# A change to a kernel

A Trainium2 kernel in Tile. Each change is traced through the code before it is run; then its result is given, and at the end why.

## The inputs

From the reference program:

~~~python
D_MODEL = 1024
BATCH = 1
SEQ = 1024
DEPTH = 2
DEC_BATCH = 8
DEC_SEQ = 4
PAST_LEN = 8192
PAGE_SIZE = 128
N_META = 16
N_EVEN = (DEPTH + 1) // 2
N_ODD = DEPTH // 2
H_A = 4
DK_A = 128
DV_A = 128
H_B = 4
DK_B = 64
DV_B = 128
GLA_RANK = 16
GLA_TAU = 16.0
LA_CHUNK = 32
D_INNER = 2 * D_MODEL
HEAD_P = 64
H_C = D_INNER // HEAD_P
D_STATE = 128
N_GROUPS = 4
D_CONV = 4
CONV_DIM = D_INNER + 2 * N_GROUPS * D_STATE
SSD_CHUNK = 64
D_FF = -(-8 * D_MODEL // (3 * 256)) * 256
EPS = 1e-6
IN_EVEN = 2 * H_A * DK_A + 2 * H_A * DV_A + 2 * H_B * DK_B + 2 * H_B * DV_B + GLA_RANK
OUT_EVEN = H_A * DV_A + H_B * DV_B
IN_ODD = D_INNER + CONV_DIM + H_C
kernel_name = 'hybrid_hgrn2_gla_mamba2_step'
~~~

The reference program's inputs, by name, type and shape:

~~~text
x_prompt: float32 [1, 1024, 1024]
x_sample: float32 [8, 4, 1024]
state_hgrn: float32 [1, 8, 4, 128, 128]
state_gla: float32 [1, 8, 4, 64, 128]
state_ssm: float32 [1, 8, 32, 64, 128]
state_conv: float32 [1, 8, 3, 3072]
meta_tokens: float32 [16, 1024]
hgrn_gamma: float32 [3, 512]
norm_mix_pre: float32 [2, 1024]
norm_mix_post: float32 [2, 1024]
norm_ffn_pre: float32 [2, 1024]
norm_ffn_post: float32 [2, 1024]
ev_w_in: float32 [1, 1024, 3600]
ev_w_alpha_up: float32 [1, 16, 256]
ev_b_alpha: float32 [1, 256]
ev_norm_a: float32 [1, 128]
ev_norm_b: float32 [1, 128]
ev_w_out: float32 [1, 1024, 1024]
od_w_in: float32 [1, 1024, 5152]
od_conv_w: float32 [1, 4, 3072]
od_conv_b: float32 [1, 3072]
od_dt_bias: float32 [1, 32]
od_a_log: float32 [1, 32]
od_d_skip: float32 [1, 32]
od_norm: float32 [1, 2048]
od_w_out: float32 [1, 2048, 1024]
ffn_w_gate: float32 [2, 1024, 2816]
ffn_w_up: float32 [2, 1024, 2816]
ffn_w_down: float32 [2, 2816, 1024]
~~~

## The kernel

This version passes the check below. Parts that the changes do not touch are left out, as marked.

~~~python
from contextlib import ExitStack
import numpy as np
import concourse.bass as bass
import concourse.bacc as bacc
import concourse.tile as tile
from concourse import mybir
from concourse.bass_utils import run_bass_kernel_spmd
F32 = mybir.dt.float32
F32R = mybir.dt.float32r
AF = mybir.ActivationFunctionType
ALU = mybir.AluOpType
PSUM = bass.MemoryType.PSUM
DRAM = bass.MemoryType.DRAM
P = 128
T = 1072
KD = 8
BLKS = ((0, 304), (304, 384), (688, 384))
EPS = 1e-6
FFT = 22
STRIPS = 25
STRIP = 1072
class Weights:
    def __init__(self, core, seq):
        self.core, self.seq = core, seq
        self.pos, self.done = 0, 0
        self.ready = {}
        self.reserve = 0
        self.raw = {}
        self.rpos = 0
    def _load(self):
        c = self.core
        r = c.raw_p.tile([P, 1024], F32, tag="raw", name="raw")
        c.nc.sync.dma_start(out=r, in_=self.seq[self.rpos])
        self.raw[self.rpos] = r
        self.rpos += 1
    def pump(self, limit):
        c = self.core
        while self.done < len(self.seq) and self.done - self.pos < limit and len(c.free) >= 2 + self.reserve:
# ... lines 39 to 41 left out
            hi, lo = c.strip(F32R, "wh"), c.strip(F32R, "wl")
            c.nc.scalar.activation(out=hi.t[:, :1024], in_=r, func=AF.Copy)
            c.nc.vector.tensor_tensor(out=lo.t[:, :1024], in0=r, in1=hi.t[:, :1024].bitcast(F32), op=ALU.subtract)
            self.ready[self.done] = (hi, lo)
            self.done += 1
            if self.rpos < len(self.seq) and self.rpos <= self.done:
                self._load()
    def take(self, n):
        out = []
        for _ in range(n):
            if self.pos not in self.ready:
                self.pos_need()
            out.append(self.ready.pop(self.pos))
            self.pos += 1
        return out
    def pos_need(self):
        while len(self.core.free) < 2:
            self.core.D.force()
        keep, self.reserve = self.reserve, 0
        self.pump(1)
        self.reserve = keep
class Strip:
    def __init__(self, core, i, dt, name):
        self.i = i
        self.t = core.arena.tile([P, STRIP], dt, tag=f"s{i}", name=name)
class Core:
    def __init__(self, ctx, tc, I, O):
        self.tc, self.nc = tc, tc.nc
        self.I, self.O = I, O
        E = ctx.enter_context
        self.const = E(tc.tile_pool(name="const", bufs=1))
        self.arena = E(tc.tile_pool(name="arena", bufs=1))
        self.raw_p = E(tc.tile_pool(name="rawp", bufs=2))
        self.tmp_p = E(tc.tile_pool(name="tmp", bufs=10))
        self.ev = E(tc.tile_pool(name="ev", bufs=2))
        self.ps_p = E(tc.tile_pool(name="ps", bufs=1, space=PSUM))
        self.dram = E(tc.tile_pool(name="dram", bufs=1, space=DRAM))
        self.free = list(range(STRIPS))
        self.xh = self.const.tile([P, KD, T], F32R, name="xh")
        self.xl = self.const.tile([P, KD, T], F32R, name="xl")
        self.ones = self.const.tile([P, P], F32, name="ones")
        self.nc.gpsimd.memset(self.ones, 1.0 / 1024)
        self.eps = self.const.tile([P, 1], F32, name="eps")
        self.nc.gpsimd.memset(self.eps, EPS)
        self.nw = self.load_const("nw", [P, 8, KD])
        self.ident = self.load_const("ident", [P, P])
        self.mask_c = self.load_const("mask_c", [P, P], mybir.dt.int32)
        self.mask_f = self.load_const("mask_f", [P, P], mybir.dt.int32)
        self.mask_s = self.load_const("mask_s", [48, 48], mybir.dt.int32)
        self.onehot = self.load_const("onehot", [48, 8])
        self.oh = self.dram.tile([P, 16, T], F32, name="oh")
        self.ol = self.dram.tile([P, 16, T], F32, name="ol")
        self.psn = 0
    def load_const(self, name, shape, dt=F32):
        t = self.const.tile(shape, dt, name="c_" + name)
        self.nc.sync.dma_start(out=t, in_=self.I[name])
        return t
    def strip(self, dt, name):
        while not self.free:
            self.D.force()
        i = self.free.pop(0)
        return Strip(self, i, dt, name)
    def drop(self, *ss):
        for s in ss:
            self.free.append(s.i)
    def tmp(self, n=384, dt=F32):
        t = self.tmp_p.tile([P, 384], dt, tag="t", name="t")
        return t[:, :n]
    def ps(self, n=512):
        tags = ["mm0", "mm1", "mm2", "kt", "sc", "a0", "a1", "o"][:self.nps]
        tag = tags[self.psn % len(tags)]
        self.psn += 1
        return self.ps_p.tile([P, 512], F32, tag=tag, name="ps")[:, :n]
    nps = 8
    def mm3(self, out, w, x, first, last):
        nc = self.nc
        (wh, wl), (xh, xl) = w, x
        nc.tensor.matmul(out, lhsT=wh, rhs=xh, start=first, stop=False)
        nc.tensor.matmul(out, lhsT=wl, rhs=xh, start=False, stop=False)
        nc.tensor.matmul(out, lhsT=wh, rhs=xl, start=False, stop=last)
    def proj(self, unit, b):
        c0, n = BLKS[b]
        ps = self.ps(n)
        hi, lo = unit
        for k in range(KD):
            s = slice(k * P, (k + 1) * P)
            self.mm3(ps, (hi.t[:, s], lo.t[:, s]),
                     (self.xh[:, k, c0:c0 + n], self.xl[:, k, c0:c0 + n]), k == 0, k == KD - 1)
        return ps
    def split(self, src, hi, lo):
        self.nc.scalar.activation(out=hi, in_=src, func=AF.Copy)
        self.nc.vector.tensor_tensor(out=lo, in0=src, in1=hi.bitcast(F32), op=ALU.subtract)
    def rstd(self, ss, n, inv=None):
        nc = self.nc
        mean = self.ps(n)
        nc.tensor.matmul(mean, lhsT=self.ones if inv is None else inv, rhs=ss, start=True, stop=True)
        r0, u = self.tmp(n), self.tmp(n)
        nc.scalar.activation(out=u, in_=mean, func=AF.Ln, bias=self.eps)
        nc.scalar.activation(out=r0, in_=u, func=AF.Exp, scale=-0.5)
        nc.scalar.activation(out=u, in_=r0, func=AF.Square)
        nc.vector.scalar_tensor_tensor(out=u, in0=mean, scalar=EPS, in1=u, op0=ALU.add, op1=ALU.mult)
        nc.vector.tensor_scalar(out=u, in0=u, scalar1=-0.5, scalar2=1.5, op0=ALU.mult, op1=ALU.add)
        nc.vector.tensor_tensor(out=r0, in0=u, in1=r0, op=ALU.mult)
        return r0
    def sumsq(self, acc, c0, n):
        nc = self.nc
        ss = self.tmp(n)
        nc.scalar.activation(out=ss, in_=acc[0].t[:, c0:c0 + n], func=AF.Square)
        for k in range(1, KD):
            sq = self.tmp(n)
            nc.scalar.activation(out=sq, in_=acc[k].t[:, c0:c0 + n], func=AF.Square)
            nc.vector.tensor_tensor(out=ss, in0=ss, in1=sq, op=ALU.add)
            yield
        self.ss = ss
    def prenorm(self, acc, b, w):
        nc = self.nc
        c0, n = BLKS[b]
        yield from self.sumsq(acc, c0, n)
        r = self.rstd(self.ss, n)
        yield
        for k in range(KD):
            xn = self.tmp(n)
            nc.vector.scalar_tensor_tensor(out=xn, in0=acc[k].t[:, c0:c0 + n], scalar=self.nw[:, w, k:k + 1],
                                           in1=r, op0=ALU.mult, op1=ALU.mult)
            self.split(xn, self.xh[:, k, c0:c0 + n], self.xl[:, k, c0:c0 + n])
            yield
    def postnorm(self, acc, b, w, src, dst):
        nc = self.nc
        c0, n = BLKS[b]
        yield from self.sumsq(acc, c0, n)
        r = self.rstd(self.ss, n)
        yield
        for k in range(KD):
            x = self.tmp(n)
            nc.sync.dma_start(out=x, in_=src[:, k, c0:c0 + n])
            a = acc[k].t[:, c0:c0 + n]
# ... lines 178 to 182 left out
    def ffn_gu(self, units, hid, b):
        nc = self.nc
        self.D.need(("xn", b))
        c0, n = BLKS[b]
        for i in range(2):
            pg = self.proj(units[2 * i], b)
            yield
            pu = self.proj(units[2 * i + 1], b)
            sg = self.tmp(n)
            nc.scalar.activation(out=sg, in_=pg, func=AF.Silu)
            hd = self.tmp(n)
            nc.vector.tensor_tensor(out=hd, in0=sg, in1=pu, op=ALU.mult)
            self.split(hd, hid[2 * i].t[:, c0:c0 + n], hid[2 * i + 1].t[:, c0:c0 + n])
            yield
    def kblock(self, units, src, acc, b, first):
        nc = self.nc
        c0, n = BLKS[b]
        for m in range(KD):
# ... lines 201 to 207 left out
            if first:
                nc.scalar.activation(out=a, in_=ps, func=AF.Copy)
            else:
                nc.vector.tensor_tensor(out=a, in0=a, in1=ps, op=ALU.add)
            yield
    def ffn(self, W, side):
        acc = None
        hid = [self.strip(F32R, f"hid{i}") for i in range(4)]
        ng = FFT // 2
        for g in range(ng):
            lead = 2 if g + 1 < ng else 0
            gu = W.take(4)
            if g + 1 < ng:
# ... lines 221 to 235 left out
                for u in dn:
                    self.drop(*u)
            else:
                dn = W.take(2)
                for b in range(3):
# ... lines 241 to 246 left out
                W.pump(4)
    def spill(self, kt, b, src):
        c0, n = BLKS[b]
        hi, lo = self.tmp(n, F32R), self.tmp(n, F32R)
        self.split(src, hi, lo)
        self.nc.sync.dma_start(out=self.oh[:, kt, c0:c0 + n], in_=hi.bitcast(F32))
        self.nc.sync.dma_start(out=self.ol[:, kt, c0:c0 + n], in_=lo.bitcast(F32))
    def fetch(self, k0, b):
        c0, n = BLKS[b]
        for h in range(0, KD, 4):
            for dst, src in ((self.xh, self.oh), (self.xl, self.ol)):
                self.nc.sync.dma_start(out=dst[:, h:h + 4, c0:c0 + n].bitcast(F32), in_=src[:, k0 + h:k0 + h + 4, c0:c0 + n])
    def even_setup(self):
        nc, I = self.nc, self.I
        self.rm = self.strip(F32, "rm")
        nc.sync.dma_start(out=self.rm.t, in_=I["rm_even"])
        self.small = self.ev.tile
        gam = self.ev.tile([P, 3, 4], F32, name="gam", bufs=1)
        nc.sync.dma_start(out=gam, in_=I["gam"])
        mx = self.ev.tile([P, 4], F32, name="gmx", bufs=1)
        nc.vector.tensor_tensor(out=mx, in0=gam[:, 0, :], in1=gam[:, 1, :], op=ALU.max)
        nc.vector.tensor_tensor(out=mx, in0=mx, in1=gam[:, 2, :], op=ALU.max)
        nc.vector.tensor_tensor(out=gam, in0=gam, in1=mx.unsqueeze(1).to_broadcast([P, 3, 4]), op=ALU.subtract)
        nc.scalar.activation(out=gam, in_=gam, func=AF.Exp)
        sm = self.ev.tile([P, 4], F32, name="gsm", bufs=1)
        nc.vector.tensor_tensor(out=sm, in0=gam[:, 0, :], in1=gam[:, 1, :], op=ALU.add)
        nc.vector.tensor_tensor(out=sm, in0=sm, in1=gam[:, 2, :], op=ALU.add)
        nc.vector.reciprocal(out=sm, in_=sm)
        self.lb = self.ev.tile([P, 4], F32, name="lb", bufs=1)
        self.oml = self.ev.tile([P, 4], F32, name="oml", bufs=1)
        nc.vector.tensor_tensor(out=self.lb, in0=gam[:, 0, :], in1=sm, op=ALU.mult)
        nc.vector.tensor_scalar(out=self.oml, in0=self.lb, scalar1=-1.0, scalar2=1.0, op0=ALU.mult, op1=ALU.add)
        self.balpha = self.ev.tile([P, 2], F32, name="balpha", bufs=1)
        nc.sync.dma_start(out=self.balpha, in_=I["balpha"])
        self.wup = self.ev.tile([16, 256], F32, name="wup", bufs=1)
        nc.sync.dma_start(out=self.wup, in_=I["wup"])
        self.hnorm = self.ev.tile([P, 2], F32, name="hnorm", bufs=1)
        nc.sync.dma_start(out=self.hnorm, in_=I["hnorm"])
        self.inv128 = self.ev.tile([P, P], F32, name="inv128", bufs=1)
        nc.gpsimd.memset(self.inv128, 1.0 / 128)
        self.m0 = self.ev.tile([48, 2, 48], F32, name="m0", bufs=1)
        nc.gpsimd.memset(self.m0, 0.0)
        self.mring = self.strip(F32, "mring")
        nc.gpsimd.memset(self.mring.t[:, :768], 0.0)
        self.wa = self.strip(F32, "wa")
        self.wc = self.strip(F32, "wc")
        self.mi = self.ki = self.si = self.oi = 0
    def even_units(self):
        I = self.I
        u = lambda n, a, b: [I[n][j] for j in range(a, b)]
        s = u("ev_f", 0, 2) + u("ev_v", 0, 2) + u("ev_q", 0, 2)
        s += u("ev_f", 2, 4) + u("ev_v", 2, 4) + u("ev_q", 2, 4)
        s += u("ev_g", 0, 2) + u("ev_al", 0, 1) + u("ev_kb", 0, 1) + u("ev_vb", 0, 2) + u("ev_qb", 0, 1)
        s += u("ev_g", 2, 4) + u("ev_kb", 1, 2) + u("ev_vb", 2, 4) + u("ev_qb", 1, 2)
        s += u("ev_gb", 0, 4) + u("ev_out", 0, 8)
        return s
    def new_pair(self, i):
        pr = type("Pair", (), {})()
        pr.i, pr.gla = i, i >= 2
        pr.nk = 1 if pr.gla else 2
        pr.E, pr.K, pr.q, pr.v = [], [], [], []
        pr.d1 = self.ev.tile([P, pr.nk, 17], F32, name="d1")
        pr.d2 = self.ev.tile([P, pr.nk, 17], F32, name="d2")
        pr.es = self.ev.tile([P, pr.nk, 17], F32, name="es")
        pr.ess = self.ev.tile([P, pr.nk, 8], F32, name="ess")
        pr.scale = 1.0 / 16 if pr.gla else 1.0
        self.nc.gpsimd.memset(pr.d1, 0.0)
        return pr
    def decay(self, pr, i, b):
        nc = self.nc
        c0, n = BLKS[b]
        E = pr.E[i].t[:, c0:c0 + n]
        nc.vector.tensor_tensor_scan(out=E, data0=self.rm.t[:, c0:c0 + n], data1=E, initial=0.0,
                                     op0=ALU.mult, op1=ALU.add)
        p0 = 48 if b == 0 else 0
        nch = (n - p0) // 64
        ch = (c0 + p0 - 48) // 64
        view = E[:, p0:].rearrange("p (c j) -> p c j", j=64)
        d1 = pr.d1[:, i, ch:ch + nch]
        nc.vector.tensor_copy(out=d1, in_=view[:, :, 31])
        nc.vector.tensor_tensor(out=view, in0=view, in1=d1.unsqueeze(2).to_broadcast([P, nch, 64]), op=ALU.subtract)
        nc.vector.tensor_copy(out=pr.d2[:, i, 1 + ch:1 + ch + nch], in_=view[:, :, 63])
        if b == 0:
            nc.vector.tensor_copy(out=pr.d2[:, i, 0:1], in_=E[:, 47:48])
            nc.scalar.activation(out=pr.ess[:, i, :], in_=E[:, 3:32:4], func=AF.Exp, scale=pr.scale)
        if b == 2:
            nc.vector.tensor_tensor(out=pr.es[:, i, :], in0=pr.d1[:, i, :], in1=pr.d2[:, i, :], op=ALU.add)
            nc.scalar.activation(out=pr.es[:, i, :], in_=pr.es[:, i, :], func=AF.Exp, scale=pr.scale)
        K = pr.K[i].t[:, c0:c0 + n]
        if pr.gla:
            nc.scalar.activation(out=K, in_=E, func=AF.Exp, scale=-pr.scale)
        else:
            t = self.tmp(n)
            nc.scalar.activation(out=t, in_=E, func=AF.Exp, scale=-1.0)
            h = 2 * pr.i + i
            nc.vector.scalar_tensor_tensor(out=K, in0=K, scalar=self.oml[:, h:h + 1], in1=t, op0=ALU.mult, op1=ALU.mult)
        nc.scalar.activation(out=E, in_=E, func=AF.Exp, scale=pr.scale)
    def ev_f(self, pr, i, b, ps):
        nc = self.nc
        c0, n = BLKS[b]
        if b == 0:
            pr.E.append(self.strip(F32, "E"))
            pr.K.append(self.strip(F32, "K"))
            pr.q.append(pr.E[i])
        h = 2 * pr.i + i
        E, K = pr.E[i].t[:, c0:c0 + n], pr.K[i].t[:, c0:c0 + n]
        nc.scalar.activation(out=E, in_=ps, func=AF.Sigmoid)
        nc.scalar.activation(out=K, in_=ps, func=AF.Sigmoid, scale=-1.0)
        nc.scalar.activation(out=E, in_=E, func=AF.Ln, scale=self.oml[:, h:h + 1], bias=self.lb[:, h:h + 1])
        self.decay(pr, i, b)
    def ev_alow(self, b, ps):
        c0, n = BLKS[b]
        if b == 0:
            self.alow = self.strip(F32, "alow")
        self.nc.scalar.activation(out=self.alow.t[:16, c0:c0 + n], in_=ps[:16], func=AF.Copy)
    def ev_alpha(self, pr, b):
        nc = self.nc
        c0, n = BLKS[b]
        if b == 0:
            pr.E.append(self.strip(F32, "E"))
            pr.K.append(self.strip(F32, "K"))
        j = pr.i - 2
        ps = self.ps(n)
        nc.tensor.matmul(ps, lhsT=self.wup[:, j * P:(j + 1) * P], rhs=self.alow.t[:16, c0:c0 + n], start=True, stop=True)
        u, a = self.tmp(n), self.tmp(n)
        nc.vector.tensor_scalar(out=u, in0=ps, scalar1=self.balpha[:, j:j + 1], scalar2=None, op0=ALU.add)
        nc.vector.scalar_tensor_tensor(out=a, in0=u, scalar=-1.0, in1=u, op0=ALU.mult, op1=ALU.min)
        nc.scalar.activation(out=a, in_=a, func=AF.Exp)
        nc.scalar.activation(out=a, in_=a, func=AF.Ln, bias=1.0)
        nc.vector.scalar_tensor_tensor(out=pr.E[0].t[:, c0:c0 + n], in0=u, scalar=0.0, in1=a,
                                       op0=ALU.min, op1=ALU.subtract)
        self.decay(pr, 0, b)
    def ev_k(self, pr, b, ps):
        c0, n = BLKS[b]
        K = pr.K[0].t[:, c0:c0 + n]
        self.nc.vector.tensor_tensor(out=K, in0=ps, in1=K, op=ALU.mult)
    def ev_q(self, pr, i, b, ps):
        nc = self.nc
        c0, n = BLKS[b]
        if not pr.gla:
            E = pr.E[i].t[:, c0:c0 + n]
            nc.vector.tensor_tensor(out=E, in0=ps, in1=E, op=ALU.mult)
            return
        if b == 0:
            pr.q = [self.strip(F32, "q0"), self.strip(F32, "q1")]
            nc.gpsimd.memset(pr.q[0].t[64:], 0.0)
            nc.gpsimd.memset(pr.q[1].t[:64], 0.0)
        for e in range(2):
            r = slice(64 * e, 64 * e + 64)
            nc.vector.scalar_tensor_tensor(out=pr.q[e].t[r, c0:c0 + n], in0=ps[r], scalar=0.125,
                                           in1=pr.E[0].t[r, c0:c0 + n], op0=ALU.mult, op1=ALU.mult)
    def proj_v(self, pr, units, b):
# ... lines 399 to 401 left out
        for t in ((0, 1, 2), (3, 4, 5), (6, 7, 8))[b]:
            c0 = 0 if t == 0 else 48 + P * (t - 1)
            ps = self.ps(256)
            for k in range(KD):
# ... lines 406 to 410 left out
                nc.tensor.matmul(ps, lhsT=xl, rhs=hi.t[:, s], start=False, stop=k == KD - 1)
            nc.scalar.activation(out=self.vt(pr, t), in_=ps, func=AF.Copy)
            yield
    def vt(self, pr, t):
        return pr.v[t // 4].t[:, (t % 4) * 256:(t % 4) * 256 + 256]
    def bank(self, tag):
        return self.ps_p.tile([P, 512], F32, tag=tag, name="b_" + tag)
    def rstd_small(self, ss, n, inv):
        nc = self.nc
        v = self.ev.tile([P, n], F32, name="rs_v")
        r = self.ev.tile([P, n], F32, name="rs_r")
        u = self.ev.tile([P, n], F32, name="rs_u")
# ... lines 423 to 430 left out
    def gscan(self, pr):
        nc, I, O = self.nc, self.I, self.O
        nk, q, K = pr.nk, pr.q, pr.K
# ... lines 434 to 468 left out
        S = self.sslot(nk)
# ... lines 470 to 494 left out
        for t in range(1, 9):
# ... lines 496 to 505 left out
            M = self.mring.t[:, self.mi * 256:self.mi * 256 + 256].rearrange("p (e i) -> p e i", e=2)
# ... lines 507 to 511 left out
            A = []
            for c in range(2):
# ... lines 514 to 516 left out
                for e in range(2):
                    if pr.gla:
                        nc.tensor.matmul(ba[64 * e:64 * e + 64, :P], lhsT=kT[r, 64 * e:64 * e + 64],
                                         rhs=vt[r, e * P:(e + 1) * P], start=True, stop=True)
                    else:
                        nc.tensor.matmul(ba[:, e * P:(e + 1) * P], lhsT=kT[r, e * P:(e + 1) * P],
                                         rhs=vt[r, e * P:(e + 1) * P], start=True, stop=True)
            Ss = [S]
            for c in range(2):
                Sn = self.sslot(nk)
                nc.vector.tensor_tensor(out=Sn, in0=S, in1=A[c][:, :nk * P].rearrange("p (i d) -> p i d", i=nk), op=ALU.add)
                ci = 2 * (t - 1) + c + 1
                nc.vector.tensor_tensor(out=Sn, in0=Sn, in1=pr.es[:, :, ci:ci + 1].to_broadcast([P, nk, P]), op=ALU.mult)
                S = Sn
                Ss.append(S)
# ... lines 532 to 540 left out
            ss = self.ev.tile([P, 2], F32, name="oss")
            ob = self.oslot()
            for e in range(2):
                nc.scalar.activation(out=ob[:, e, :], in_=bo[:, e * P:(e + 1) * P], func=AF.Square,
                                     accum_out=ss[:, e:e + 1])
            r = self.rstd_small(ss, 2, 1.0 / 128)
            nc.vector.tensor_tensor(out=ob, in0=bo[:, :256].rearrange("p (e d) -> p e d", e=2),
                                    in1=r.unsqueeze(2).to_broadcast([P, 2, P]), op=ALU.mult)
            yield
            b = self.bank("kt")
            for e in range(2):
                nc.tensor.transpose(b[:, e * P:(e + 1) * P], ob[:, e, :], self.ident)
            for e in range(2):
                nc.scalar.activation(out=q[e].t[:, cs], in_=b[:, e * P:(e + 1) * P], func=AF.Copy)
            yield
        for i in range(nk):
# ... lines 557 to 559 left out
            self.drop(*pr.E)
    def kslot(self):
        self.ki = (self.ki + 1) % 2
        return self.wa.t[:, self.ki * 256:self.ki * 256 + 256]
    def oslot(self):
        self.oi = (self.oi + 1) % 2
        return self.wa.t[:, 512 + self.oi * 256:768 + self.oi * 256].rearrange("p (e d) -> p e d", e=2)
    def sslot(self, nk):
        self.si = (self.si + 1) % 4
        return self.wc.t[:, self.si * 256:self.si * 256 + nk * P].rearrange("p (e d) -> p e d", e=nk)
    def ev_g(self, pr, e, b, ps):
        c0, n = BLKS[b]
        sg, of = self.tmp(n), self.tmp(n)
        self.nc.scalar.activation(out=sg, in_=ps, func=AF.Silu)
        w = self.hnorm[:, 1:2] if pr.gla else self.hnorm[:, 0:1]
        self.nc.vector.scalar_tensor_tensor(out=of, in0=pr.q[e].t[:, c0:c0 + n], scalar=w, in1=sg,
                                            op0=ALU.mult, op1=ALU.mult)
        self.spill(2 * pr.i + e, b, of)
        if b == 2:
            self.drop(pr.q[e])
    def even(self, W, side):
        D = self.D
        self.nps = 3
        W.reserve = 3
        self.even_setup()
        prs = [None] * 4
        def cols(fn, unit):
            for b in range(3):
                ps = self.proj(unit, b)
                fn(b, ps)
                yield
        def f_v(pr):
            for i in range(2):
                u, = W.take(1)
                yield from cols(lambda b, ps: self.ev_f(pr, i, b, ps), u)
                self.drop(*u)
                W.pump(2)
            yield from v_only(pr)
        def v_only(pr):
            us = W.take(2)
            W.pump(1)
            for b in range(3):
                yield from self.proj_v(pr, us, b)
            for u in us:
                self.drop(*u)
            W.pump(2)
        def simple(fn):
            u, = W.take(1)
            W.pump(1)
            yield from cols(fn, u)
            self.drop(*u)
            W.pump(2)
        pr = prs[0] = self.new_pair(0)
# ... lines 613 to 625 left out
        pr = prs[1] = self.new_pair(1)
# ... lines 627 to 634 left out
        pr = prs[2] = self.new_pair(2)
# ... lines 636 to 644 left out
        pr = prs[3] = self.new_pair(3)
# ... lines 646 to 673 left out
        for b in range(3):
            c0, n = BLKS[b]
            for m in range(KD):
                ps = self.proj(us[m], b)
                self.nc.scalar.activation(out=acc[m].t[:, c0:c0 + n], in_=ps, func=AF.Copy)
                yield
            side(b, acc)
# ... lines 681 to 684 left out
    def odd_units(self):
        I = self.I
        u = lambda n, a, b: [I[n][j] for j in range(a, b)]
        x = lambda g: u("od_x", 4 * g, 4 * g + 4) + u("od_x", 16 + g, 17 + g) + u("od_x", 20 + g, 21 + g)
        z = lambda g: u("od_z", 4 * g, 4 * g + 4)
        s = u("od_dt", 0, 1)
        for g in range(4):
            s += x(g) + z(g)
        return s + [I["od_out"][h, m] for h in range(2) for m in range(8)]
    def odd_setup(self):
        nc, I = self.nc, self.I
        od = self.ev.tile
        def load(name, shape):
            t = od(shape, F32, name="o_" + name, bufs=1)
            nc.sync.dma_start(out=t, in_=I[name])
            return t
        self.convw = load("convw", [P, 24, 5])
        self.dtb = load("dtb", [32, 1])
        self.aneg = load("alog", [32, 1])
        self.dskip = load("dskip", [P, 16])
        self.odn = load("odn", [P, 16])
        nc.scalar.activation(out=self.aneg, in_=self.aneg, func=AF.Exp)
        nc.vector.tensor_scalar(out=self.aneg, in0=self.aneg, scalar1=-1.0, scalar2=None, op0=ALU.mult)
        self.inv512 = od([P, P], F32, name="inv512", bufs=1)
        nc.gpsimd.memset(self.inv512, 1.0 / 512)
        self.m0o = od([48, 48], F32, name="m0o", bufs=1)
        nc.gpsimd.memset(self.m0o, 0.0)
        self.cum_d = self.dram.tile([32, T], F32, name="cum_d")
        self.tok = self.strip(F32, "tok")
        self.dtT, self.ddT, self.cumT = [
            self.tok.t[:, j * 288:(j + 1) * 288].rearrange("p (t h) -> p t h", t=9) for j in range(3)]
        self.cvm = self.strip(F32, "cvm")
        self.cvi = self.cvw = self.cvo = 0
        self.cbr = self.strip(F32, "cbr")
        nc.gpsimd.memset(self.cbr.t[:, :256], 0.0)
        self.ci = self.cbi = 0
    def dt_block(self, b, ps):
        nc = self.nc
        c0, n = BLKS[b]
        H = slice(0, 32)
        if b == 0:
            self.dts, self.cums, self.rmo = self.strip(F32, "dts"), self.strip(F32, "cums"), self.strip(F32, "rmo")
            nc.sync.dma_start(out=self.rmo.t[H], in_=self.I["rm_odd"][H])
        x, u, s, q, p = [self.tmp(n)[H] for _ in range(5)]
        nc.vector.tensor_scalar(out=x, in0=ps[H], scalar1=self.dtb, scalar2=None, op0=ALU.add)
        nc.vector.scalar_tensor_tensor(out=u, in0=x, scalar=-1.0, in1=x, op0=ALU.mult, op1=ALU.min)
        nc.scalar.activation(out=u, in_=u, func=AF.Exp)
        nc.vector.tensor_scalar(out=s, in0=u, scalar1=2.0, scalar2=None, op0=ALU.add)
        nc.vector.reciprocal(out=s, in_=s)
        nc.vector.tensor_tensor(out=s, in0=u, in1=s, op=ALU.mult)
        nc.vector.tensor_tensor(out=q, in0=s, in1=s, op=ALU.mult)
        nc.vector.tensor_scalar(out=p, in0=q, scalar1=2.0 / 15, scalar2=None, op0=ALU.mult)
        for d in (13, 11, 9, 7, 5, 3):
            nc.vector.scalar_tensor_tensor(out=p, in0=p, scalar=2.0 / d, in1=q, op0=ALU.add, op1=ALU.mult)
# ... lines 739 to 741 left out
        cum = self.cums.t[H, c0:c0 + n]
        nc.vector.tensor_scalar(out=u, in0=dt, scalar1=self.aneg, scalar2=None, op0=ALU.mult)
        nc.vector.tensor_tensor_scan(out=cum, data0=self.rmo.t[H, c0:c0 + n], data1=u, initial=0.0,
                                     op0=ALU.mult, op1=ALU.add)
        nc.sync.dma_start(out=self.cum_d[:, c0:c0 + n], in_=cum)
        p0 = 48 if b == 0 else 0
        segs = [(p0, (n - p0) // P, P)] + ([(0, 8, 4), (32, 1, 16)] if b == 0 else [])
        for o, k, l in segs:
            cv = cum[:, o:o + k * l].rearrange("p (k l) -> p k l", l=l)
            dv = q[:, o:o + k * l].rearrange("p (k l) -> p k l", l=l)
            nc.vector.tensor_tensor(out=dv, in0=cv[:, :, l - 1:l].to_broadcast([32, k, l]), in1=cv, op=ALU.subtract)
        nc.scalar.activation(out=q, in_=q, func=AF.Exp)
        nc.vector.tensor_tensor(out=q, in0=q, in1=dt, op=ALU.mult)
        for t in ((0, 1, 2), (3, 4, 5), (6, 7, 8))[b]:
            o, w = self.tile_cols(t)
            bk = self.bank("kt")
            for j, src in enumerate((dt, q, cum)):
                nc.tensor.transpose(bk[:w, 32 * j:32 * j + 32], src[:, o - c0:o - c0 + w], self.ident[:32, :32])
            for j, dst in enumerate((self.dtT, self.ddT, self.cumT)):
                nc.scalar.activation(out=dst[:w, t], in_=bk[:w, 32 * j:32 * j + 32], func=AF.Copy)
        if b == 2:
            self.drop(self.dts, self.cums, self.rmo)
    @staticmethod
    def tile_cols(t):
        return (0, 48) if t == 0 else (48 + P * (t - 1), P)
    def conv_in(self, gr, j, b, ps):
        nc = self.nc
        c0, n = BLKS[b]
        if b == 0:
            cv = self.strip(F32, "cv")
            gr.cv[j] = cv
            self.cvw = (self.cvw + 1) % 4
            win = self.cvm.t[:, self.cvw * 56:self.cvw * 56 + 56].rearrange("p (s k) -> p s k", s=8)
            gr.win[j] = win
            nc.gpsimd.memset(cv.t[:, 0:3], 0.0)
            nc.vector.tensor_copy(out=win[:, :, 0:3], in_=gr.cin[:, j].rearrange("p (s k) -> p s k", s=8))
            nc.scalar.activation(out=win[:, :, 3:7], in_=ps[:, :32].rearrange("p (s k) -> p s k", s=8), func=AF.Copy)
            nc.scalar.activation(out=cv.t[:, 3:3 + n - 32], in_=ps[:, 32:], func=AF.Copy)
            return
        cv, win = gr.cv[j], gr.win[j]
        nc.scalar.activation(out=cv.t[:, c0 - 29:c0 - 29 + n], in_=ps, func=AF.Copy)
        if b < 2:
            return
        m = 4 * gr.g + j if j < 4 else 16 + 4 * (j - 4) + gr.g
        x = self.strip(F32, "xs")
        gr.X[j] = x
        w = self.convw[:, m]
        nc.vector.tensor_copy(out=gr.cop[:, j], in_=cv.t[:, 1040:1043])
        nc.vector.tensor_copy(out=gr.cos[:, j].rearrange("p (s k) -> p s k", s=8), in_=win[:, :, 4:7])
        for out, src in ((x.t[:, :32].rearrange("p (s k) -> p s k", s=8), lambda k: win[:, :, k:k + 4]),
                         (x.t[:, 32:], lambda k: cv.t[:, k:k + 1040])):
            nc.scalar.activation(out=out, in_=src(0), func=AF.Identity, scale=w[:, 0:1], bias=w[:, 4:5])
            for k in range(1, 4):
                nc.vector.scalar_tensor_tensor(out=out, in0=src(k), scalar=w[:, k:k + 1], in1=out,
                                               op0=ALU.mult, op1=ALU.add)
        nc.scalar.activation(out=x.t, in_=x.t, func=AF.Silu)
        self.drop(cv)
        if j == 5:
            O, g = self.O, gr.g
            for a, f, c in ((0, 4 * g, 4), (4, 16 + g, 1), (5, 20 + g, 1)):
                nc.sync.dma_start(out=O["cv_p"][:, f:f + c], in_=gr.cop[:, a:a + c])
                nc.sync.dma_start(out=O["cv_s"][:, f:f + c], in_=gr.cos[:, a:a + c])
    def new_group(self, g):
        gr = type("Group", (), {})()
        gr.g, gr.X, gr.cv, gr.win = g, [None] * 6, [None] * 6, [None] * 6
        k = g % 2
        v = self.cvm.t
        gr.cin = v[:, 224 + 144 * k:368 + 144 * k].rearrange("p (j c) -> p j c", j=6)
        gr.cos = v[:, 512 + 144 * k:656 + 144 * k].rearrange("p (j c) -> p j c", j=6)
        gr.cop = v[:, 800 + 18 * k:818 + 18 * k].rearrange("p (j c) -> p j c", j=6)
        for a, f, c in ((0, 4 * g, 4), (4, 16 + g, 1), (5, 20 + g, 1)):
            self.nc.sync.dma_start(out=gr.cin[:, a:a + c], in_=self.I["cv_in"][:, f:f + c])
        return gr
    def od_z(self, g, i, b, ps):
        c0, n = BLKS[b]
        z = self.tmp(n)
        self.nc.scalar.activation(out=z, in_=ps, func=AF.Silu)
        self.nc.sync.dma_start(out=self.z_d[:, 4 * g + i, c0:c0 + n], in_=z)
    def sscan(self, gr):
        nc, I, O = self.nc, self.I, self.O
        g = gr.g
        X, Bm, Cm = gr.X[:4], gr.X[4], gr.X[5]
        hs = slice(8 * g, 8 * g + 8)
        st2, wk, ek, mk, sp = self.st2, self.wk, self.ek, self.mk, self.spx
        S = None
        for t in range(9):
            c0, w = self.tile_cols(t)
            cs = slice(c0, c0 + w)
            cb = self.cbs[t % 2]
            cumb = cb.t[:, :8 * w].rearrange("p (h i) -> p h i", h=8)
            nc.sync.dma_start(out=cumb, in_=self.cum_d[hs, cs].unsqueeze(0).to_broadcast([P, 8, w]))
            bx = self.bank("kt")
            for p in range(4):
# ... lines 835 to 839 left out
            BT = self.cbr.t[:, 256 + P * self.ci:384 + P * self.ci]
            nc.scalar.activation(out=BT[:w], in_=bc[:w, :P], func=AF.Copy)
            if t == 0:
                cbm = self.m0o
                nc.vector.copy_predicated(out=cbm, mask=self.mask_s, data=bc[:48, P:P + 48])
            else:
                cbm = self.cbr.t[:, P * self.ci:P * self.ci + P]
                nc.vector.copy_predicated(out=cbm, mask=self.mask_f, data=bc[:, P:2 * P])
            xdt = wk.t[:, 0:512].rearrange("p (h d) -> p h d", h=8)
            xde = wk.t[:, 512:1024].rearrange("p (h d) -> p h d", h=8)
            xv = bx[:w].rearrange("p (h d) -> p h d", h=8)
            nc.vector.tensor_tensor(out=xdt[:w], in0=xv, in1=self.dtT[:w, t, hs].unsqueeze(2).to_broadcast([w, 8, 64]), op=ALU.mult)
            nc.vector.tensor_tensor(out=xde[:w], in0=xv, in1=self.ddT[:w, t, hs].unsqueeze(2).to_broadcast([w, 8, 64]), op=ALU.mult)
            M = mk.t[:, :8 * w].rearrange("p (h i) -> p h i", h=8)
            for h in range(8):
                nc.vector.tensor_scalar(out=M[:w, h], in0=cumb[:w, h], scalar1=self.cumT[:w, t, 8 * g + h:8 * g + h + 1],
                                        scalar2=0.0, op0=ALU.subtract, op1=ALU.min)
            nc.scalar.activation(out=M[:w], in_=M[:w], func=AF.Exp)
            nc.vector.tensor_tensor(out=M[:w], in0=M[:w], in1=cbm[:w].unsqueeze(1).to_broadcast([w, 8, w]), op=ALU.mult)
            E = ek.t[:, :4 * w].rearrange("p (q i) -> p q i", q=4)
            ns = 8 if t == 0 else 1
            cd = self.ev.tile([P, 8, ns], F32, name=f"cd{ns}")
            for e in range(2):
                r = slice(64 * e, 64 * e + 64)
                nc.scalar.activation(out=E[r], in_=cumb.rearrange("p (q e) i -> p q e i", e=2)[r, :, e], func=AF.Exp)
            nc.scalar.activation(out=cd, in_=cumb[:, :, 3:32:4] if t == 0 else cumb[:, :, w - 1:w], func=AF.Exp)
            yield
            by = self.bank("a0")
            yi = by[:, :4 * w].rearrange("p (q i) -> p q i", q=4)
            for h in range(8):
                r = slice(64 * (h % 2), 64 * (h % 2) + 64)
# ... lines 871 to 874 left out
            if t == 0:
                for s2 in range(4):
                    nc.sync.dma_start(out=sp.t[:, :1024].rearrange("p (s d) -> p s d", s=2),
                                        in_=I["ss_in"][:, 2 * s2:2 * s2 + 2, 512 * g:512 * g + 512])
                    for j in range(2):
# ... lines 880 to 884 left out
                        xm = self.tmp_p.tile([P, 512], F32, tag="xm", name="xm", bufs=1)
                        nc.vector.tensor_scalar(out=xm[:48], in0=wk.t[:48, 512:1024], scalar1=self.onehot[:, s:s + 1],
                                                scalar2=None, op0=ALU.mult)
                        bu = self.bank("o")
                        nc.tensor.matmul(bu, lhsT=BT[:48], rhs=xm[:48], start=True, stop=True)
                        S3 = S0.rearrange("p (h d) -> p h d", h=8)
                        nc.vector.tensor_tensor(out=S3, in0=S3, in1=cd[:, :, s:s + 1].to_broadcast([P, 8, 64]), op=ALU.mult)
                        nc.vector.tensor_tensor(out=S0, in0=S0, in1=bu, op=ALU.add)
                        yield
# ... lines 894 to 897 left out
                S = st2.t[:, :512]
                nc.scalar.activation(out=S, in_=bu, func=AF.Copy)
                nc.vector.tensor_tensor(out=y[:, :, :32], in0=yx[:, :, :32], in1=E[:, :, :32], op=ALU.mult)
                nc.vector.tensor_tensor(out=y[:, :, :32], in0=y[:, :, :32], in1=yi[:, :, :32], op=ALU.add)
                nc.scalar.activation(out=y[:, :, 32:], in_=yi[:, :, 32:], func=AF.Copy)
            else:
                for p in range(4):
# ... lines 905 to 908 left out
                nc.vector.tensor_tensor(out=Sn.rearrange("p (h d) -> p h d", h=8), in0=S.rearrange("p (h d) -> p h d", h=8),
                                        in1=cd.to_broadcast([P, 8, 64]), op=ALU.mult)
                nc.vector.tensor_tensor(out=Sn, in0=Sn, in1=bu, op=ALU.add)
                S = Sn
# ... lines 913 to 920 left out
    def sgate(self, gr):
        nc = self.nc
        g, X = gr.g, gr.X[:4]
        for b in range(3):
            c0, n = BLKS[b]
            ss = self.tmp(n)
            for p in range(4):
                z = self.tmp(n)
                nc.sync.dma_start(out=z, in_=self.z_d[:, 4 * g + p, c0:c0 + n])
                x = X[p].t[:, c0:c0 + n]
                nc.vector.tensor_tensor(out=x, in0=x, in1=z, op=ALU.mult)
                if p == 0:
                    nc.scalar.activation(out=ss, in_=x, func=AF.Square)
                else:
                    nc.scalar.activation(out=z, in_=x, func=AF.Square)
                    nc.vector.tensor_tensor(out=ss, in0=ss, in1=z, op=ALU.add)
            yield
            r = self.rstd(ss, n, self.inv512)
            for p in range(4):
                x = X[p].t[:, c0:c0 + n]
                nc.vector.scalar_tensor_tensor(out=x, in0=x, scalar=self.odn[:, 4 * g + p:4 * g + p + 1], in1=r,
                                               op0=ALU.mult, op1=ALU.mult)
                self.spill(4 * g + p, b, x)
            yield
        self.drop(*X)
    def odd(self, W, side):
        D = self.D
        self.nps = 3
        W.reserve = 4
        self.odd_setup()
        self.z_d = self.dram.tile([P, 16, T], F32, name="z_d")
        grs = [None] * 4
        def simple(fn):
            u, = W.take(1)
            W.pump(1)
            for b in range(3):
                ps = self.proj(u, b)
                fn(b, ps)
                yield
            self.drop(*u)
            W.pump(2)
# ... lines 962 to 975 left out
        self.st2, self.wk, self.ek, self.mk, self.spx = [self.strip(F32, n) for n in ("ST", "wk", "ek", "mk", "ssm")]
        self.cbs = [self.strip(F32, "cumb") for _ in range(2)]
        for g in range(4):
            D.add(self.sscan(grs[g]), RATE[3] if g < 3 else RATE[4], ("scan", g))
            for i in range(4):
                yield from simple(lambda b, ps: self.od_z(g, i, b, ps))
# ... lines 982 to 991 left out
        for m in range(KD):
            acc.append(self.strip(F32, f"acc{m}"))
            yield from simple(lambda b, ps: self.nc.scalar.activation(
                out=acc[m].t[:, BLKS[b][0]:BLKS[b][0] + BLKS[b][1]], in_=ps, func=AF.Copy))
        D.need(("gate", 3))
        self.drop(self.tok, self.cvm, self.cbr, self.st2, self.wk, self.ek, self.mk, self.spx, *self.cbs)
# ... lines 998 to 1014 left out
    def ffn_units(self, l):
        I = self.I
        s = []
        for g in range(FFT // 2):
            for j in (2 * g, 2 * g + 1):
                s += [I[f"wg{l}"][j], I[f"wu{l}"][j]]
            s += [I[f"wd{l}"][2 * g], I[f"wd{l}"][2 * g + 1]]
        return s
RATE = [0.6, 0.8, 1.5, 0.9, 0.9, 3.0]
class Driver:
    def __init__(self):
        self.sides = []
    def add(self, gen, rate, key=None):
        self.sides.append([gen, rate, 0.0, key])
    def step(self):
        if self.sides:
            s = self.sides[0]
            s[2] += s[1]
            while s[2] >= 1:
                s[2] -= 1
                try:
                    next(s[0])
                except StopIteration:
                    self.sides.pop(0)
                    break
    def run(self, main):
        for _ in main:
            self.step()
    def force(self):
        assert self.sides, "out of storage"
        try:
            next(self.sides[0][0])
        except StopIteration:
            self.sides.pop(0)
    def need(self, key):
        if any(s[3] == key for s in self.sides):
            while True:
                s = self.sides.pop(0)
                for _ in s[0]:
                    pass
                if s[3] == key:
                    break
    def drain(self):
        for s in self.sides:
            for _ in s[0]:
                pass
        self.sides = []
def cols(w):
    k, n = w.shape
    return np.ascontiguousarray(w.reshape(8, P, n // P, P).transpose(2, 1, 0, 3).reshape(n // P, P, 1024))
def vcols(w):
    k, n = w.shape
    return np.ascontiguousarray(w.reshape(2, 4, P, n // 256, 256).transpose(3, 0, 2, 1, 4).reshape(-1, P, 1024))
def pad(w):
    return np.concatenate([w, np.zeros((w.shape[0], P - w.shape[1]), w.dtype)], 1)
def fm(v):
    v = np.asarray(v)
    return np.ascontiguousarray(np.moveaxis(v.reshape(v.shape[:-1] + (-1, P)), -1, 0))
def resets(chunk):
    r = np.ones((T,), np.float32)
    r[0:32:4] = 0
    r[32] = 0
    r[48::chunk] = 0
    return np.ascontiguousarray(np.broadcast_to(r, (P, T)))
# ... lines 1079 to 1119 left out
OUTS = dict(y=(P, KD, T), hg_p=(P, 4, P), gl_p=(P, 2, P), ss_p=(P, 2048), cv_p=(P, 24, 3),
            hg_s=(P, 4, 1024), gl_s=(P, 2, 1024), ss_s=(P, 8, 2048), cv_s=(P, 24, 24))
def results(r):
    c = np.ascontiguousarray
    y = r["y"].transpose(2, 1, 0).reshape(T, 1024)
    gl = lambda a, n: a.reshape(2, 64, 2, n, P).transpose(3, 2, 0, 1, 4).reshape(1, n, 4, 64, P)
    return (c(y[48:])[None], c(y[:32]).reshape(8, 4, 1024),
            c(r["hg_p"].transpose(1, 0, 2))[None, None], c(gl(r["gl_p"], 1)),
            c(r["ss_p"].T).reshape(1, 1, 32, 64, P), c(r["cv_p"].transpose(2, 1, 0)).reshape(1, 1, 3, 3072),
            c(r["hg_s"].reshape(P, 4, 8, P).transpose(2, 1, 0, 3))[None], c(gl(r["gl_s"], 8)),
            c(r["ss_s"].transpose(1, 2, 0)).reshape(1, 8, 32, 64, P),
            c(r["cv_s"].reshape(P, 24, 8, 3).transpose(2, 3, 1, 0)).reshape(1, 8, 3, 3072))
def build(tc, I, O):
    nc = tc.nc
    with ExitStack() as ctx:
        c = Core(ctx, tc, I, O)
        W = Weights(c, c.even_units() + c.ffn_units(0) + c.odd_units() + c.ffn_units(1))
        D = c.D = Driver()
        x1, x2, x3 = [c.dram.tile([P, KD, T], F32, name=f"x{j}") for j in (1, 2, 3)]
# ... lines 1139 to 1150 left out
        def boundary(w, src, dst, last=False):
            def side(b, acc):
                def gen():
                    yield from c.postnorm(acc, b, w, src, dst)
                    if not last:
                        yield from c.prenorm(acc, b, w + 1)
                    if b == 2:
                        c.drop(*acc)
                D.add(gen(), RATE[5], ("xn", b))
            return side
# ... lines 1161 to 1165 left out
def kernel(**inputs):
    arrays = layout(inputs)
    nc = bacc.Bacc("TRN2", target_bir_lowering=False, num_devices=1)
    I = {n: nc.dram_tensor("in_" + n, a.shape, mybir.dt.from_np(a.dtype), kind="ExternalInput").ap()
         for n, a in arrays.items()}
    O = {n: nc.dram_tensor("out_" + n, s, F32, kind="ExternalOutput").ap() for n, s in OUTS.items()}
    with tile.TileContext(nc) as tc:
        build(tc, I, O)
    r = run_bass_kernel_spmd(nc, [{"in_" + n: a for n, a in arrays.items()}], core_ids=[0])
    return results({n: np.asarray(r.results[0]["out_" + n]) for n in OUTS})
~~~

## The check

Each version is built for the chip and then run in the instruction-level simulator with its race detector on. The run must end, and the outputs must be finite and agree with the reference within bounds. A version can fail by a data race, a semaphore race, a deadlock, NaN or inf, wrong values, a read of memory that it has not written, or a refusal by the build. The simulator fills memory that was never written with NaN and refuses most reads of bytes that still belong to an earlier tile. Tile gives a tile its slot at its first write; tiles of one tag take their slots in the order in which the code first writes them, while other ready work may be reordered; a deadlock over slots is found when the kernel is built.

## Change 1, to the kernel above

~~~diff
--- before.py
+++ after.py
@@ -16,6 +16,7 @@
 KD = 8
 BLKS = ((0, 304), (304, 384), (688, 384))
 EPS = 1e-6
+EXPMAX = 4.0e18
 FFT = 22
 STRIPS = 25
 STRIP = 1072
@@ -81,8 +82,9 @@
         self.xl = self.const.tile([P, KD, T], F32R, name="xl")
         self.ones = self.const.tile([P, P], F32, name="ones")
         self.nc.gpsimd.memset(self.ones, 1.0 / 1024)
-        self.eps = self.const.tile([P, 1], F32, name="eps")
-        self.nc.gpsimd.memset(self.eps, EPS)
+        self.eps = self.const.tile([P, 2], F32, name="eps")
+        self.nc.gpsimd.memset(self.eps[:, 0:1], EPS)
+        self.nc.gpsimd.memset(self.eps[:, 1:2], 4 * EPS)
         self.nw = self.load_const("nw", [P, 8, KD])
         self.ident = self.load_const("ident", [P, P])
         self.mask_c = self.load_const("mask_c", [P, P], mybir.dt.int32)
@@ -131,15 +133,15 @@
     def split(self, src, hi, lo):
         self.nc.scalar.activation(out=hi, in_=src, func=AF.Copy)
         self.nc.vector.tensor_tensor(out=lo, in0=src, in1=hi.bitcast(F32), op=ALU.subtract)
-    def rstd(self, ss, n, inv=None):
+    def rstd(self, ss, n, inv=None, eps=EPS):
         nc = self.nc
         mean = self.ps(n)
         nc.tensor.matmul(mean, lhsT=self.ones if inv is None else inv, rhs=ss, start=True, stop=True)
         r0, u = self.tmp(n), self.tmp(n)
-        nc.scalar.activation(out=u, in_=mean, func=AF.Ln, bias=self.eps)
+        nc.scalar.activation(out=u, in_=mean, func=AF.Ln, bias=self.eps[:, 0:1] if eps == EPS else self.eps[:, 1:2])
         nc.scalar.activation(out=r0, in_=u, func=AF.Exp, scale=-0.5)
         nc.scalar.activation(out=u, in_=r0, func=AF.Square)
-        nc.vector.scalar_tensor_tensor(out=u, in0=mean, scalar=EPS, in1=u, op0=ALU.add, op1=ALU.mult)
+        nc.vector.scalar_tensor_tensor(out=u, in0=mean, scalar=eps, in1=u, op0=ALU.add, op1=ALU.mult)
         nc.vector.tensor_scalar(out=u, in0=u, scalar1=-0.5, scalar2=1.5, op0=ALU.mult, op1=ALU.add)
         nc.vector.tensor_tensor(out=r0, in0=u, in1=r0, op=ALU.mult)
         return r0
@@ -256,6 +258,14 @@
         for h in range(0, KD, 4):
             for dst, src in ((self.xh, self.oh), (self.xl, self.ol)):
                 self.nc.sync.dma_start(out=dst[:, h:h + 4, c0:c0 + n].bitcast(F32), in_=src[:, k0 + h:k0 + h + 4, c0:c0 + n])
+    def sigmoid(self, ps, n):
+        nc = self.nc
+        s = self.tmp(n)
+        nc.scalar.activation(out=s, in_=ps, func=AF.Exp, scale=-1.0)
+        nc.vector.tensor_scalar(out=s, in0=s, scalar1=EXPMAX, scalar2=None, op0=ALU.min)
+        nc.scalar.activation(out=s, in_=s, func=AF.Ln, bias=1.0)
+        nc.scalar.activation(out=s, in_=s, func=AF.Exp, scale=-1.0)
+        return s
     def even_setup(self):
         nc, I = self.nc, self.I
         self.rm = self.strip(F32, "rm")
@@ -338,8 +348,7 @@
         else:
             t = self.tmp(n)
             nc.scalar.activation(out=t, in_=E, func=AF.Exp, scale=-1.0)
-            h = 2 * pr.i + i
-            nc.vector.scalar_tensor_tensor(out=K, in0=K, scalar=self.oml[:, h:h + 1], in1=t, op0=ALU.mult, op1=ALU.mult)
+            nc.vector.tensor_tensor(out=K, in0=K, in1=t, op=ALU.mult)
         nc.scalar.activation(out=E, in_=E, func=AF.Exp, scale=pr.scale)
     def ev_f(self, pr, i, b, ps):
         nc = self.nc
@@ -350,9 +359,11 @@
             pr.q.append(pr.E[i])
         h = 2 * pr.i + i
         E, K = pr.E[i].t[:, c0:c0 + n], pr.K[i].t[:, c0:c0 + n]
-        nc.scalar.activation(out=E, in_=ps, func=AF.Sigmoid)
-        nc.scalar.activation(out=K, in_=ps, func=AF.Sigmoid, scale=-1.0)
-        nc.scalar.activation(out=E, in_=E, func=AF.Ln, scale=self.oml[:, h:h + 1], bias=self.lb[:, h:h + 1])
+        f = self.sigmoid(ps, n)
+        nc.vector.tensor_scalar(out=f, in0=f, scalar1=self.oml[:, h:h + 1], scalar2=self.lb[:, h:h + 1],
+                                op0=ALU.mult, op1=ALU.add)
+        nc.vector.tensor_scalar(out=K, in0=f, scalar1=-1.0, scalar2=1.0, op0=ALU.mult, op1=ALU.add)
+        nc.scalar.activation(out=E, in_=f, func=AF.Ln)
         self.decay(pr, i, b)
     def ev_alow(self, b, ps):
         c0, n = BLKS[b]
@@ -569,10 +580,10 @@
         return self.wc.t[:, self.si * 256:self.si * 256 + nk * P].rearrange("p (e d) -> p e d", e=nk)
     def ev_g(self, pr, e, b, ps):
         c0, n = BLKS[b]
-        sg, of = self.tmp(n), self.tmp(n)
-        self.nc.scalar.activation(out=sg, in_=ps, func=AF.Silu)
+        of = self.sigmoid(ps, n)
+        self.nc.vector.tensor_tensor(out=of, in0=ps, in1=of, op=ALU.mult)
         w = self.hnorm[:, 1:2] if pr.gla else self.hnorm[:, 0:1]
-        self.nc.vector.scalar_tensor_tensor(out=of, in0=pr.q[e].t[:, c0:c0 + n], scalar=w, in1=sg,
+        self.nc.vector.scalar_tensor_tensor(out=of, in0=pr.q[e].t[:, c0:c0 + n], scalar=w, in1=of,
                                             op0=ALU.mult, op1=ALU.mult)
         self.spill(2 * pr.i + e, b, of)
         if b == 2:
@@ -699,6 +710,7 @@
             nc.sync.dma_start(out=t, in_=I[name])
             return t
         self.convw = load("convw", [P, 24, 5])
+        nc.scalar.activation(out=self.convw, in_=self.convw, func=AF.Copy, scale=0.5)
         self.dtb = load("dtb", [32, 1])
         self.aneg = load("alog", [32, 1])
         self.dskip = load("dskip", [P, 16])
@@ -794,7 +806,8 @@
             for k in range(1, 4):
                 nc.vector.scalar_tensor_tensor(out=out, in0=src(k), scalar=w[:, k:k + 1], in1=out,
                                                op0=ALU.mult, op1=ALU.add)
-        nc.scalar.activation(out=x.t, in_=x.t, func=AF.Silu)
+        nc.scalar.activation(out=cv.t, in_=x.t, func=AF.Tanh)
+        nc.vector.scalar_tensor_tensor(out=x.t, in0=cv.t, scalar=1.0, in1=x.t, op0=ALU.add, op1=ALU.mult)
         self.drop(cv)
         if j == 5:
             O, g = self.O, gr.g
@@ -815,7 +828,8 @@
     def od_z(self, g, i, b, ps):
         c0, n = BLKS[b]
         z = self.tmp(n)
-        self.nc.scalar.activation(out=z, in_=ps, func=AF.Silu)
+        self.nc.scalar.activation(out=z, in_=ps, func=AF.Tanh, scale=0.5)
+        self.nc.vector.scalar_tensor_tensor(out=z, in0=z, scalar=1.0, in1=ps, op0=ALU.add, op1=ALU.mult)
         self.nc.sync.dma_start(out=self.z_d[:, 4 * g + i, c0:c0 + n], in_=z)
     def sscan(self, gr):
         nc, I, O = self.nc, self.I, self.O
@@ -851,11 +865,11 @@
             nc.vector.tensor_tensor(out=xdt[:w], in0=xv, in1=self.dtT[:w, t, hs].unsqueeze(2).to_broadcast([w, 8, 64]), op=ALU.mult)
             nc.vector.tensor_tensor(out=xde[:w], in0=xv, in1=self.ddT[:w, t, hs].unsqueeze(2).to_broadcast([w, 8, 64]), op=ALU.mult)
             M = mk.t[:, :8 * w].rearrange("p (h i) -> p h i", h=8)
-            for h in range(8):
-                nc.vector.tensor_scalar(out=M[:w, h], in0=cumb[:w, h], scalar1=self.cumT[:w, t, 8 * g + h:8 * g + h + 1],
-                                        scalar2=0.0, op0=ALU.subtract, op1=ALU.min)
+            nc.vector.tensor_tensor(out=M[:w], in0=cumb[:w], in1=self.cumT[:w, t, hs].unsqueeze(2).to_broadcast([w, 8, w]),
+                                    op=ALU.subtract)
             nc.scalar.activation(out=M[:w], in_=M[:w], func=AF.Exp)
-            nc.vector.tensor_tensor(out=M[:w], in0=M[:w], in1=cbm[:w].unsqueeze(1).to_broadcast([w, 8, w]), op=ALU.mult)
+            nc.vector.scalar_tensor_tensor(out=M[:w], in0=M[:w], scalar=1.0, in1=cbm[:w].unsqueeze(1).to_broadcast([w, 8, w]),
+                                           op0=ALU.min, op1=ALU.mult)
             E = ek.t[:, :4 * w].rearrange("p (q i) -> p q i", q=4)
             ns = 8 if t == 0 else 1
             cd = self.ev.tile([P, 8, ns], F32, name=f"cd{ns}")
@@ -935,7 +949,7 @@
                     nc.scalar.activation(out=z, in_=x, func=AF.Square)
                     nc.vector.tensor_tensor(out=ss, in0=ss, in1=z, op=ALU.add)
             yield
-            r = self.rstd(ss, n, self.inv512)
+            r = self.rstd(ss, n, self.inv512, 4 * EPS)
             for p in range(4):
                 x = X[p].t[:, c0:c0 + n]
                 nc.vector.scalar_tensor_tensor(out=x, in0=x, scalar=self.odn[:, 4 * g + p:4 * g + p + 1], in1=r,
~~~

### Trace

1. The diff, hunk by hunk.
- `EXPMAX = 4.0e18`: new constant.
- `eps` becomes [P, 2], with two GpSimd memsets.
- `rstd` takes `eps` and picks a column as bias.
- New `sigmoid`: one tile of tag "t", Exp, min, Ln, Exp, reading PSUM `ps`.
- `decay`: the `oml` factor leaves K.
- `ev_f`: f, K and E are built from `sigmoid`.
- `ev_g`: Silu becomes `ps * sigmoid`.
- `odd_setup`: `convw` halved in place.
- `conv_in`: Tanh into `cv.t`, then (tanh+1)·x.
- `od_z`: Tanh with scale 0.5, then (tanh+1)·ps.
- `sscan`: one broadcast subtract; the clamp moves from before Exp to after it.
- `sgate`: `rstd(..., 4 * EPS)`.

2. `eps`. The memsets write `eps[:, 0:1]` and `eps[:, 1:2]`, so both columns have a writer before `bias=` reads them. The second starts 4 bytes in, aligned for fp32. `eps == EPS` is false for 4e-6, so `sgate` gets column 1, and `scalar=eps` uses the same value.

3. `sigmoid`. The chain is s = exp(-x), min(s, 4e18), ln(s+1), exp(-that) = 1/(1+e^-x). Can the first Exp overflow? fp32 exp overflows above about 88.7, so x must fall below -88.7. `ps` is a projection of normalised activations; the input draw is not printed, so this is unlikely but not excluded. If it occurs, min(inf, 4e18) = 4e18 and ln gives 42.8. `bias=1.0` is a constant of the form already used in `ev_alpha`, and the Trainium skill (ScalarE: Activation LUTs) says bias may be an immediate. The constant EXPMAX, just under 2^62 = 4.6e18, keeps the input of Ln bounded.

4. `ev_f` and `decay`. Old: E = ln(oml·σ + lb), K = σ(-x)·oml·t. New: f = oml·σ + lb, E = ln f, K = (1 − f)·t. With oml = 1 − lb, 1 − f = oml·(1 − σ) = oml·σ(-x), so removing `oml` in `decay` is matched. Cancellation near f = 1 costs about 1e-7 absolute, plus the error of the Exp/Ln chain. The two pointer scalars `oml` and `lb` are both fp32 in `ev`. K is written by `tensor_scalar(out=K, ...)` before `decay` reads it. Does tag "t" run short? f is last read by the Ln into E, then `decay` takes t: two tiles against `bufs=10`. The removed `h` in `decay` has no other printed use.

5. `ev_g`. `of = ps · σ(ps)` is Silu, with one PSUM input on VectorE and one SBUF input, which is legal. The next instruction reads and writes `of` at identical addresses. Tiles of tag "t" per call fall from 4 (sg, of, hi, lo) to 3. `ps` now lives until the VectorE read; with `nps = 3` the tags mm0, mm1, mm2 rotate, and that read depends only on the sigmoid chain written just before it, so no slot cycle forms.

6. `convw` and `conv_in`. All five columns are halved, taps 0 to 3 and bias 4, so x.t holds y = c/2. Then (tanh(y)+1)·y = c·(1+tanh(c/2))/2 = Silu(c), exact. `cop` and `cos` copy the raw `cv` and `win`, untouched by the scale. Is `cv.t` overwritten too soon? Its readers, `cv.t[:, 1040:1043]` and `cv.t[:, k:k + 1040]`, are written earlier in the code on the same tile, so Tile orders the Tanh after them. Is the Tanh input fully written? `x.t[:, :32]` and `x.t[:, 32:]` cover 32 + 1040 = 1072 columns. The write fills all of `cv.t` before the VectorE read, and `self.drop(cv)` follows both.

7. `od_z` and `sgate`. z = (tanh(p/2)+1)·p = 2·Silu(p). In `sgate`, x becomes 2x, the mean square 4m, and 2x/sqrt(4m + 4·EPS) = x/sqrt(m + EPS). The factor cancels. `z_d` is read only in `sgate` among printed lines.

8. `sscan`, shapes. `cumT[:w, t, hs]` is [w, 8], broadcast to [w, 8, w], and `hs` = 8g..8g+8 equals the old index `8 * g + h`. At t = 0, w = 48 and M uses 384 columns; at t = 1 to 8, w = 128 and 1024 ≤ 1072. Both SBUF inputs start at partition 0. `cbm[:w]` broadcast is partition plus two free dims, with step 0 in the middle; the Trainium skill does not say that `scalar_tensor_tensor` refuses this form, so a small build risk stays open.

9. `sscan`, values. M[j, h, i] = cum[i] − cum[j] now enters Exp unclamped. `aneg` = −exp(alog) and dt > 0, so cum falls along a chunk, and for i < j the difference is positive: the sum of dt·|A| over up to 127 steps, since `segs` uses length P. At t = 0 segments are 4 or 16 long, so the difference stays small. At t = 1 to 8, an average dt·|A| above 88.7/127 = 0.70 in any of 32 heads overflows. Ordinary Mamba2 draws (A up to 16, dt up to 0.1 or more) reach 1.6 per step, 203 over a tile. The draw is unprinted, yet inf in M is probable.

10. Does that inf survive? The next line is `op0=ALU.min` with `scalar=1.0`, then `op1=ALU.mult` by `cbm`. min(inf, 1) = 1, and 1 × 0 = 0 where `copy_predicated` left the memset zeros of `cbr.t[:, :256]` or `m0o`. The order matters: inf × 0 would be NaN, and the min comes first. For every d, min(exp(d), 1) = exp(min(d, 0)), so values equal the old ones. The Trainium skill (ScalarE: Activation LUTs) describes out-of-range inputs as clamped or saturated, never faulting. The inf exists for one instruction, in `mk.t`, and the next instruction reads it there. The stated check demands finite outputs; whether an inf in an intermediate tile stops the run is not given by the printed lines.

11. Neighbours. The eight `tensor_scalar` calls carried no hand-written waits; Tile draws VectorE → ScalarE → VectorE on M. No new PSUM tile appears. New PSUM readers (ScalarE then VectorE on `ps` in `ev_g`, `od_z`) are chained through `s` and `z`, so they cannot collide. The `eps` tile grows by 4 bytes per partition, inside its padded slot. Parts of `sscan`, `odd`, `even` and `layout` are left out.

12. Weighing. No race, slot cycle, unwritten read or algebraic mismatch follows from steps 2 to 11. The riskiest new access is the unclamped `activation(out=M[:w], in_=M[:w], func=AF.Exp)`, which probably writes inf at t ≥ 1. The line `scalar=1.0, ... op0=ALU.min, op1=ALU.mult` closes it before any product or matmul. The possible faults rank as a stop on that transient inf first, then a build refusal of the broadcast operand, then tolerance on K. None is certain, so a pass is forecast, with the non-finite stop a close second.

Verdict before the run: it passes the check (chance of passing: 57 in 100).

### Result

The version produced NaN or inf.

~~~text
NonfiniteError: dt.float32@mk_14038_set:[[1072, 128], [1, 1024]]_acted has 29 nonfinite elements, 0.022125244140625%
~~~

## Trying a fix

Steps 9, 10 and 12 found this: `mk_14038_set` is M at t ≥ 1, 128 × 1024, with 29 nonfinite elements (0.0221 %) straight after Exp. A repair must bound the exponent beforehand. `sigmoid` has the same late clamp and gets the same order.

~~~diff
--- before.py
+++ after.py
@@ -17,5 +17,5 @@
 BLKS = ((0, 304), (304, 384), (688, 384))
 EPS = 1e-6
-EXPMAX = 4.0e18
+EXPMAX = 42.0
 FFT = 22
 STRIPS = 25
@@ -262,6 +262,6 @@
         nc = self.nc
         s = self.tmp(n)
-        nc.scalar.activation(out=s, in_=ps, func=AF.Exp, scale=-1.0)
-        nc.vector.tensor_scalar(out=s, in0=s, scalar1=EXPMAX, scalar2=None, op0=ALU.min)
+        nc.vector.tensor_scalar(out=s, in0=ps, scalar1=-EXPMAX, scalar2=None, op0=ALU.max)
+        nc.scalar.activation(out=s, in_=s, func=AF.Exp, scale=-1.0)
         nc.scalar.activation(out=s, in_=s, func=AF.Ln, bias=1.0)
         nc.scalar.activation(out=s, in_=s, func=AF.Exp, scale=-1.0)
@@ -868,7 +868,7 @@
             nc.vector.tensor_tensor(out=M[:w], in0=cumb[:w], in1=self.cumT[:w, t, hs].unsqueeze(2).to_broadcast([w, 8, w]),
                                     op=ALU.subtract)
+            nc.vector.tensor_scalar(out=M[:w], in0=M[:w], scalar1=0.0, scalar2=None, op0=ALU.min)
             nc.scalar.activation(out=M[:w], in_=M[:w], func=AF.Exp)
-            nc.vector.scalar_tensor_tensor(out=M[:w], in0=M[:w], scalar=1.0, in1=cbm[:w].unsqueeze(1).to_broadcast([w, 8, w]),
-                                           op0=ALU.min, op1=ALU.mult)
+            nc.vector.tensor_tensor(out=M[:w], in0=M[:w], in1=cbm[:w].unsqueeze(1).to_broadcast([w, 8, w]), op=ALU.mult)
             E = ek.t[:, :4 * w].rearrange("p (q i) -> p q i", q=4)
             ns = 8 if t == 0 else 1
~~~

M is at most 0 before Exp, so Exp gives at most 1, and the product equals the old one. In `sigmoid` the exponent is at most 42, so Exp gives about 1.7e18, which Ln takes. No tile is added; M gains one VectorE instruction in place. The remaining risk is a fault that the stop hid: the halved `convw`, the Tanh forms, or the tolerance on K = 1 − f. The algebra of all three holds, so a pass is likely. Chance of passing: 88 in 100.

The patched version passed the check.

The run confirms that bounding the input of Exp ends the stop, and that the halved `convw`, the Tanh forms and K = 1 − f stay within bounds; it was not run on a chip. The patch cures the fault. It keeps the broadcast subtract and gives up the clamp after Exp, at the cost of one VectorE instruction per tile. The reordered clamp in `sigmoid` was not tested alone and is not proven necessary.

## Why change 1 failed

The rule comes from the check, which lists NaN or inf as a failure, and from the message with its `_acted`: an activation's result is tested when produced, before the later `scalar=1.0` min acts. Before the change, `op1=ALU.min` with `scalar2=0.0` kept the input of the Exp at or below zero.

Likely only the checker objects: `op0=ALU.min` makes the overflowed value 1 before `op1=ALU.mult` meets the masked zeros (not run on a chip).

The trace in hindsight. Step 9 found the overflow: "inf in M is probable". Step 10 set it aside: "whether an inf in an intermediate tile stops the run is not given by the printed lines". Step 12 then treated the min as the line that "closes it". The unchecked assumption was that only outputs are tested. The check lists NaN or inf as a failure of its own, beside wrong values. With step 9, that pointed to this failure.

Step 10's "never faulting" is not stated by the page it cites, which speaks of clamping out-of-range inputs, while the simulator's result was non-finite.

Step 8's build risk did not occur: the failing version reached simulation. Step 4's K cancellation remains in the patched version and stays within bounds. Step 3 made the same mistake as step 10: it let `min(inf, 4e18)` excuse an overflow that this check would have stopped at the Exp itself. The message did not name that Exp, and the patched version bounds its input, so its pass does not show whether the overflow could occur.

To carry over. When a change moves a clamp from before an Exp to after it, check that the Exp's input still stays below the overflow point over the whole tile, masked entries included, and keep the clamp in front where it may not. An overflow there fails this check even if the next instruction would remove it.
